# A change to a kernel

A Trainium2 kernel in raw Bass. Each change is traced through the code before it is run; then its result is given, and at the end why.

## The inputs

From the reference program:

~~~python
D_MODEL = 1024
BATCH = 1
SEQ = 512
DEPTH = 2
GRID_W = 64
CTX_LEN = 256
N_MOD = 6
NORM_EPS = 1e-6
HEAD_DIM = 64
RWKV_HEADS = 6
RWKV_W = RWKV_HEADS * HEAD_DIM
DECAY_LORA = 64
ICLR_LORA = 64
GATE_LORA = 160
GN_EPS = 64e-5
MLA_HEADS = 6
MLA_NOPE = 64
MLA_ROPE = 32
MLA_V = 64
MLA_W = MLA_HEADS * MLA_V
Q_LORA = 256
KV_LORA = 128
MLA_SCALE = (MLA_NOPE + MLA_ROPE) ** -0.5
ROPE_BASE = 10000.0
Q_BLOCK = 128
FOURIER_GROUPS = 4
FOURIER_CH = 64
FOURIER_W = FOURIER_GROUPS * FOURIER_CH
D_MIX = RWKV_W + MLA_W + FOURIER_W
IN_SIZES = (RWKV_W, RWKV_W, RWKV_W, DECAY_LORA, ICLR_LORA, GATE_LORA, Q_LORA, KV_LORA, MLA_ROPE, FOURIER_W)
D_IN = 3 * RWKV_W + DECAY_LORA + ICLR_LORA + GATE_LORA + Q_LORA + KV_LORA + MLA_ROPE + FOURIER_W
N_EXPERTS = 16
EC_CAPACITY = 2
EXPERT_FF = 1024
kernel_name = "hybrid_rwkv7_mla_fnet_ec_moe_diffusion"
~~~

The reference program's inputs, by name, type and shape:

~~~text
x: float32 [1, 512, 1024]
c: float32 [1, 1024]
ctx: float32 [1, 256, 1024]
c_ctx: float32 [1024]
w_mod: float32 [2, 1024, 6144]
b_mod: float32 [2, 6144]
g_pre_mix: float32 [2, 1024]
g_post_mix: float32 [2, 1024]
g_pre_ffn: float32 [2, 1024]
g_post_ffn: float32 [2, 1024]
w_in: float32 [2, 1024, 2112]
w_out: float32 [2, 1024, 1024]
conv_rkv: float32 [2, 3, 1152]
rwkv_w0: float32 [2, 2, 384]
rwkv_w2: float32 [2, 2, 64, 384]
rwkv_a0: float32 [2, 2, 384]
rwkv_a2: float32 [2, 2, 64, 384]
rwkv_g2: float32 [2, 160, 384]
rwkv_k_k: float32 [2, 384]
rwkv_k_a: float32 [2, 384]
rwkv_r_k: float32 [2, 6, 64]
rwkv_lnx_w: float32 [2, 384]
rwkv_lnx_b: float32 [2, 384]
mla_g_q: float32 [2, 256]
mla_w_qup: float32 [2, 256, 576]
mla_g_kv: float32 [2, 128]
mla_w_kvup: float32 [2, 128, 768]
w_fourier: float32 [2, 256, 256]
w_router: float32 [2, 1024, 16]
w_expert_gate: float32 [2, 16, 1024, 1024]
w_expert_up: float32 [2, 16, 1024, 1024]
w_expert_down: float32 [2, 16, 1024, 1024]
~~~

## The kernel

This version passes the check below. Parts that the changes do not touch are left out, as marked.

~~~python
from contextlib import ExitStack
# ... lines 2 to 7 stand in the diff
P = 128
D = 1024
KT = D // P
SEQ, CTX = 512, 256
NTOK = SEQ + CTX
NT = NTOK // P
CT_TILES = CTX // P
# ... lines 15 to 21 left out
GATE_LORA = 160
MLA_SCALE = 96.0 ** -0.5
NE = 16
FF = 1024
CAP_X = 2 * SEQ // NE
CAP_C = 2 * CTX // NE
SLOTS = CAP_X + CAP_C
DECAY = 0.6065306597126334
CH = 64
NCH = NTOK // CH
NCH_C = CTX // CH
LEVELS = 6
C_RKV, C_LORA, C_GD, C_GD2, C_QD, C_KVD, C_KR, C_F = 0, 9, 10, 11, 12, 14, 15, 16
NCHUNK_IN = 18
# ... lines 36 to 46 stand in the diff
VEC = {}
_at = 0
for _name, _n in (("b_mod", 48), ("g_pre_mix", 8), ("g_pre_ffn", 8), ("g_post_mix", 8), ("g_post_ffn", 8),
                  ("conv", 27), ("k_k", 3), ("k_a", 3), ("r_k", 3), ("a0", 6), ("g_q", 2), ("g_kv", 1)):
# ... lines 51 to 57 stand in the diff
TOP8 = 8
def hybrid_layers(nc, x_in, ctx_in, cvec, consts, dft, rope, vecs, w_mod, w_in, w_out, lora, g2w0, lnx, w_q, w_kv,
                  w_f, w_r, w_eg, w_eu, w_ed, out, debug=None):
    with ExitStack() as ctx:
        def sb(name, shape):
            return ctx.enter_context(nc.sbuf_tensor(name, shape, F32))
        sems = {}
        def sem(name):
            if name not in sems:
                sems[name] = ctx.enter_context(nc.semaphore(name))
            return sems[name]
        ring = sb("ring", [P, RING, 2048])
        X = sb("X", [P, NT, D])
        T = sb("T", [P, NT * D])
        U = sb("U", [P, 12, NTOK])
# ... lines 73 to 75 left out
        modc = sb("modc", [P, 48, 2])
        sc_mix = sb("sc_mix", [P, KT, 2])
        sc_ffn = sb("sc_ffn", [P, KT, 2])
# ... lines 79 to 84 left out
        psum = ctx.enter_context(nc.psum_tensor("psum", [P, 8, 512], F32))
# ... lines 86 to 89 left out
        ident, ones, headones = const("ident"), const("ones"), const("headones")
        tri = const("tri").rearrange("p (d k n) -> p d k n", d=2, k=3)
        upto, ident2, iota = const("upto"), const("ident2"), const("iota")
        level = const("level").rearrange("p (d j n) -> p d j n", d=2, j=LEVELS)
        def banks(b, n=1):
            return psum[:, b:b + n, :].rearrange("p b n -> p (b n)")
        def area(at, n):
            return scr[:, at:at + n]
# ... lines 98 to 100 left out
        SEQS = ((0, CTX), (CTX, NTOK))
        LIVE = (tuple(range(NT)), tuple(range(CT_TILES, NT)))
        LIVE_SUM = (0, NT, NT + NT - CT_TILES)
        def kind(t):
            return 1 if t < CT_TILES else 0
        phase = {"pe": 0, "act": 0, "dve": 0, "pool": 0}
        def meet(eng, who):
# ... lines 108 to 117 stand in the diff
        F = area(S_F, 1536).rearrange("p (c n) -> p c n", c=2)
        COS, SIN = area(S_TAB, 768), area(S_TAB + 768, 768)
        C512 = area(4608, 2048).rearrange("p (t n) -> p t n", t=4)
# ... lines 121 to 143 left out
        at = 0
# ... lines 145 to 173 left out
        GBC = [U[:, 8:12, :].rearrange("p a n -> p (a n)")[:, 1024 * s:1024 * s + 1024] for s in range(2)]
        ZN = [area(0, 1024), area(1024, 1024)]
        DG = [area(2048, 1024), area(3072, 1024)]
        XH = U[:, 0:8, :].rearrange("p a n -> p (a n)").rearrange("p (t n) -> p t n", t=NT)
        TNT = area(0, 1024).rearrange("p (k n) -> p k n", k=KT)
        WR = area(4096, 128).rearrange("p (k n) -> p k n", k=KT)
        AFF = area(4224, 96).rearrange("p (t n) -> p t n", t=NT)
        AFT = area(4320, 768)
        WORK = area(5088, 768)
        MASK = area(5856, 768)
        MASKT = area(6624, 96).rearrange("p (t n) -> p t n", t=NT)
# ... lines 185 to 200 stand in the diff
            sp.dma_start(cv[:, :, :], cvec).then_inc(sem("c_loaded"), 16)
            sp.dma_start(cst[:, :], consts).then_inc(sem("consts_loaded"), 16)
# ... lines 203 to 229 stand in the diff
            sp.wait_ge(sem("stored"), 16 * len(LIVE[1]))
        @block.gpsimd
        def _(pool):
            who = "pool"
            for l in range(DEPTH):
# ... lines 235 to 258 left out
                meet(pool, who)
                pool.dma_start(WR, w_r[l].rearrange("(k p) n -> p k n", p=P)).then_inc(sem("wr_loaded"), 16)
# ... lines 261 to 277 stand in the diff
        def _(act):
            who = "act"
            for l in range(DEPTH):
                if l == 0:
                    act.wait_ge(sem("c_loaded"), 16)
                    act.activation(cv[:, :, :], cv[:, :, :], ACT.Silu).then_inc(sem("silu_c"), 1)
                    act.wait_ge(sem("x_loaded"), 16 * NT)
                for t in range(NT):
                    act.activation(T[:, t * D:(t + 1) * D], X[:, t, :], ACT.Square, accum_out=ss[:, t:t + 1])\
# ... lines 287 to 290 left out
                for t in range(NT):
                    act.wait_ge(sem("mix_turned"), l * NT + t + 1)
                    src = banks(2 * (t % 4), 2).rearrange("p (k n) -> p k n", k=KT)
                    for k in range(KT // 2, KT):
                        ins = act.activation(TT[:, k, t * P:(t + 1) * P], src[:, k, :], ACT.Identity,
                                             bias=modc[:, k, kind(t):kind(t) + 1], scale=sc_mix[:, k, kind(t):kind(t) + 1])
                    ins.then_inc(sem("mix_out_act"), 1)
                meet(act, who)
                for c in range(C_LORA, NCHUNK_IN):
# ... lines 300 to 302 left out
                    src = banks(2 * (c % 4), 2)[:, 0:NTOK]
# ... lines 304 to 318 left out
                for t in range(NT):
                    act.wait_ge(sem("dft64_mm"), l * NT + t + 1)
                    act.activation(Y1[:, t, :], banks(t), ACT.Copy).then_inc(sem("dft64_out"), 1)
# ... lines 322 to 416 left out
                for p in range(PAIRS):
                    act.wait_ge(sem("gate_mm"), l * PAIRS + p + 1)
                    act.activation(GT[:, p, :], banks(2 * p, 2)[:, 0:NTOK], ACT.Copy).then_inc(sem("gate_out"), 1)
                meet(act, who)
                for s in range(2 - l):
                    act.wait_ge(sem("gate_bc_mm"), (0, 4)[l] + s + 1)
                    act.activation(GBC[s], banks(4 + 2 * s, 2), ACT.Copy).then_inc(sem("gate_bc"), 1)
                for i, t in enumerate(LIVE[l]):
                    N = LIVE_SUM[l] + i + 1
                    act.wait_ge(sem("out_mm"), N)
                    act.activation(DG[0], banks(2 * (i % 2), 2), ACT.Square, accum_out=ss[:, t:t + 1]).then_inc(sem("out_ss"), 1)
                    act.wait_ge(sem("out_ms"), N)
                    act.activation(rstd[:, t:t + 1], ss[:, t:t + 1], ACT.Sqrt).then_inc(sem("out_std"), 1)
                meet(act, who)
                for i, t in enumerate(LIVE[l]):
                    act.activation(XH[:, t, :], X[:, t, :], ACT.Square, accum_out=ss[:, t:t + 1]).then_inc(sem("ffn_ss"), 1)
                act.wait_ge(sem("ffn_ms"), l + 1)
                act.activation(rstd[:, 0:NT], ss[:, 0:NT], ACT.Sqrt).then_inc(sem("ffn_std"), 1)
                for i, t in enumerate(LIVE[l]):
                    N = LIVE_SUM[l] + i + 1
                    act.wait_ge(sem("ffn_turned"), N)
                    if i >= 1:
                        act.wait_ge(sem("router_mm"), N - 1)
                    src = banks(0, 2).rearrange("p (k n) -> p k n", k=KT)
                    for k in range(KT):
                        ins = act.activation(TNT[:, k, :], src[:, k, :], ACT.Identity,
                                             bias=modc[:, 24 + k, kind(t):kind(t) + 1],
                                             scale=sc_ffn[:, k, kind(t):kind(t) + 1])
                    ins.then_inc(sem("tnt_ready"), 1)
                    act.wait_ge(sem("router_max"), N)
                    act.activation(AFF[:, t, :], banks(2)[:, 0:NE], ACT.Exp, bias=rmx[:, t:t + 1],
                                   accum_out=rsm[:, t:t + 1]).then_inc(sem("router_exp"), 1)
                for s in range(2 - l):
# ... lines 450 to 465 stand in the diff
                act.wait_ge(sem("y_ms"), l + 1)
                act.activation(rstd[:, 0:NT], ss[:, 0:NT], ACT.Sqrt).then_inc(sem("ys_std"), 1)
                meet(act, who)
        @block.vector
        def _(dve):
            who = "dve"
            def mean_square(width, want, got, n0=0):
                dve.tensor_scalar(ss[:, n0:NT], ss[:, n0:NT], 1.0 / width, EPS, ALU.mult, ALU.add).then_inc(sem(want), 1)
            for l in range(DEPTH):
                dve.wait_ge(sem("mix_ss"), NT * (l + 1))
                mean_square(D, "mix_ms", None)
# ... lines 477 to 494 left out
                for t in range(NT):
# ... lines 496 to 498 left out
                    src = banks(2 * (t % 4), 2).rearrange("p (k n) -> p k n", k=KT)
# ... lines 500 to 696 left out
                    dve.wait_ge(sem("gate_out"), l * PAIRS + p + 1)
# ... lines 698 to 708 left out
                for i, t in enumerate(LIVE[l]):
                    N = LIVE_SUM[l] + i + 1
                    dve.wait_ge(sem("out_ss"), N)
                    dve.tensor_scalar(ss[:, t:t + 1], ss[:, t:t + 1], 1.0 / D, EPS, ALU.mult, ALU.add).then_inc(sem("out_ms"), 1)
                    dve.wait_ge(sem("out_std"), N)
# ... lines 714 to 720 left out
                dve.wait_ge(sem("ffn_ss"), LIVE_SUM[l + 1])
                dve.tensor_scalar(ss[:, 0:NT], ss[:, 0:NT], 1.0 / D, EPS, ALU.mult, ALU.add).then_inc(sem("ffn_ms"), 1)
# ... lines 723 to 726 left out
                for i, t in enumerate(LIVE[l]):
                    dve.tensor_scalar(XH[:, t, :], X[:, t, :], rstd[:, t:t + 1], None, ALU.mult).then_inc(sem("xh_ready"), 1)
                dve.wait_ge(sem("wr_loaded"), 16 * (l + 1))
                for i, t in enumerate(LIVE[l]):
                    N = LIVE_SUM[l] + i + 1
                    dve.wait_ge(sem("router_mm"), N)
# ... lines 733 to 735 left out
                    dve.wait_ge(sem("router_exp"), N)
                    dve.reciprocal(rsm[:, t:t + 1], rsm[:, t:t + 1])
                    dve.drain()
                    dve.tensor_scalar(AFF[:, t, :], AFF[:, t, :], rsm[:, t:t + 1], None, ALU.mult).then_inc(sem("aff_ready"), 1)
                t0 = LIVE[l][0]
# ... lines 741 to 743 left out
                for a, b, cap in (() if l else ((0, CTX, CAP_C),)) + ((CTX, NTOK, CAP_X),):
                    src = AFT
                    for r in range(cap // TOP8):
                        dve.max(TOP[0:NE, :], src[0:NE, a:b])
                        dve.drain()
                        dve.match_replace(out=WORK[0:NE, a:b], in_to_replace=TOP[0:NE, :], in_values=src[0:NE, a:b], imm_value=-1.0)
                        dve.drain()
                        src = WORK
                dve.tensor_scalar(MASK[0:NE, t0 * P:NTOK], WORK[0:NE, t0 * P:NTOK], 0.0, None, ALU.is_lt)\
                   .then_inc(sem("mask_ready"), 1)
                dve.wait_ge(sem("mask_turned"), l + 1)
                dve.tensor_copy(MASKT[:, t0:NT, :], banks(0)[:, NE * t0:NE * NT].rearrange("p (t n) -> p t n", n=NE))\
                   .then_inc(sem("maskt_ready"), 1)
# ... lines 757 to 793 stand in the diff
                dve.wait_ge(sem("ys_std"), l + 1)
                dve.reciprocal(rstd[:, 0:NT], rstd[:, 0:NT])
                dve.drain()
                for i, t in enumerate(live):
                    dve.scalar_tensor_tensor(out=YA[:, t, :], in0=YA[:, t, :], scalar=rstd[:, t:t + 1], in1=GBC[kind(t)],
                                             op0=ALU.mult, op1=ALU.mult)
                dve.drain()
                for i, t in enumerate(live):
                    dve.tensor_tensor(X[:, t, :], X[:, t, :], YA[:, t, :], ALU.add).then_inc(sem("ffn_out"), 1)
                meet(dve, who)
        @block.tensor
        def _(pe):
            who = "pe"
            def mm(dst, lhsT, rhs, start=True, stop=True):
                return pe.matmul(dst, lhsT, rhs, start=start, stop=stop)
            pe.wait_ge(sem("consts_loaded"), 16)
            pe.wait_ge(sem("silu_c"), 1)
            for l in range(DEPTH):
                g = l * LAYER_PIECES
                for j in range(MOD_PIECES):
                    piece_ready(pe, g)
                    w = ring[:, g % RING, :].rearrange("p (k n) -> p k n", k=KT)
                    for m in range(2):
                        at = 2 * (2 * j + m)
                        for k in range(KT):
                            ins = mm(banks(0)[:, at:at + 2], w[:, k, m * P:(m + 1) * P], cv[:, k, :], k == 0, k == KT - 1)
                    ins.then_inc(sem("ring_used"), 1)
# ... lines 821 to 823 left out
                for t in range(NT):
# ... lines 825 to 828 left out
                    dst = banks(2 * (t % 4), 2).rearrange("p (k n) -> p k n", k=KT)
# ... lines 830 to 849 left out
                        pe.drain().then_inc(sem("ring_used"), 1)
# ... lines 851 to 910 left out
                def turn(i):
                    nk = (CTX if units[i][1] < CT_TILES else NTOK) // P
                    pe.wait_ge(sem("p_ready"), U0 + i + 1)
                    if i >= 1:
                        pe.wait_ge(sem("pt_ready"), U0 + i)
                    for k in range(nk):
                        ins = pe.transpose(banks(4, 2)[:, k * P:(k + 1) * P], PR[i % 2][:, k * P:(k + 1) * P], ident)
                    ins.then_inc(sem("p_turned"), 1)
# ... lines 919 to 1056 left out
                    ins.then_inc(sem("gate_mm"), 1)
# ... lines 1058 to 1061 left out
                        pe.wait_ge(sem("gate_out"), l * PAIRS + p)
# ... lines 1063 to 1077 left out
                for i, t in enumerate(LIVE[l]):
                    if i >= 2:
                        pe.wait_ge(sem("out_out"), LIVE_SUM[l] + i - 1)
# ... lines 1081 to 1086 left out
                for j in range(OUT_PIECES):
                    pe.drain().then_inc(sem("ring_used"), 1)
# ... lines 1089 to 1091 left out
                for i, t in enumerate(LIVE[l]):
                    N = LIVE_SUM[l] + i + 1
                    pe.wait_ge(sem("xh_ready"), N)
                    if i >= 1:
                        pe.wait_ge(sem("tnt_ready"), N - 1)
# ... lines 1097 to 1099 left out
                    pe.wait_ge(sem("tnt_ready"), N)
                    pe.wait_ge(sem("wr_loaded"), 16 * (l + 1))
                    if i >= 1:
                        pe.wait_ge(sem("router_exp"), N - 1)
# ... lines 1104 to 1106 left out
                pe.wait_ge(sem("aff_ready"), LIVE_SUM[l + 1])
                for t in LIVE[l]:
                    ins = pe.transpose(banks(2, 2)[0:NE, t * P:(t + 1) * P], AFF[:, t, :], ident)
                ins.then_inc(sem("aff_turned"), 1)
                pe.wait_ge(sem("mask_ready"), l + 1)
                for t in LIVE[l]:
                    ins = pe.transpose(banks(0)[:, NE * t:NE * t + NE], MASK[0:NE, t * P:(t + 1) * P], ident[0:NE, 0:NE])
                ins.then_inc(sem("mask_turned"), 1)
                pe.wait_ge(sem("maskt_ready"), l + 1)
                for t in LIVE[l]:
                    first = 0 if t < CT_TILES else CT_TILES
# ... lines 1118 to 1177 stand in the diff
    i = np.arange(P)
    same = (i[:, None] // 64) == (i[None, :] // 64)
    before = [same & (i[:, None] < i[None, :]), same & (i[:, None] > i[None, :])]
    tri = [np.stack([b | np.eye(P, dtype=bool), b, b | np.eye(P, dtype=bool)]) for b in before]
    lev = []
    for b in before:
        for j in range(LEVELS):
# ... lines 1185 to 1191 stand in the diff
    def dft(n, scale):
        a = 2 * np.pi * (np.outer(np.arange(n), np.arange(n)) % n) / n
        return np.cos(a) * scale, np.sin(a) * scale
    def tiles(a):
        return a.reshape(-1, P, a.shape[1]).transpose(1, 0, 2).reshape(P, -1)
    c5, s5 = dft(SEQ, (SEQ * 64) ** -0.5)
    c2, s2 = dft(CTX, (CTX * 64) ** -0.5)
    c6, s6 = dft(64, 1.0)
    two = np.zeros((P, 2, P))
# ... lines 1201 to 1215 left out
def kernel(**inputs):
# ... lines 1217 to 1221 left out
    def cols(x):
# ... lines 1223 to 1233 left out
    w_in = np.concatenate([w[:, :, 0:o_gd + GATE_LORA], z(32), kr[:, :, swap], z(32),
                           w[:, :, o_q:o_kr], z(64), kr, z(32), w[:, :, o_f:]], 2)
# ... lines 1236 to 1257 left out
    for name, x in arrays.items():
        sent[f"{name}_dram"] = np.ascontiguousarray(x)
        args.append(nc.dram_tensor(f"{name}_dram", x.shape, F32, kind="ExternalInput").ap())
# ... lines 1261 to 1264 left out
~~~

## The check

Each version is built for the chip and then run in the instruction-level simulator with its race detector on. The run must end, and the outputs must be finite and agree with the reference within bounds. A version can fail by a data race, a semaphore race, a deadlock, NaN or inf, wrong values, a read of memory that it has not written, or a refusal by the build. The simulator fills memory that was never written with NaN and refuses most reads of bytes that still belong to an earlier tile. The race detector takes semaphore waits and drains, with what follows from them, as order. Queue order serves between TensorE's matmuls and transposes, except in the row-tile case below; on another engine it does not order a compute instruction's write after an earlier compute instruction's read, whatever the distance. It also counts as data races, when nothing orders them, two engines on one PSUM bank and 32-partition quadrant, reads included; two matmuls from different row tiles of one tiling mode into one bank and quadrant; and two Pool instructions in which different Q7 cores both read or both write the same 16 partitions, the cores being counted from each operand's start partition. A wait on an engine's compute instruction covers its earlier compute instructions. Most reads of SBUF or PSUM bytes last written under another tensor's name are refused, padding included.

## Change 1, to the kernel above

~~~diff
--- before.py
+++ after.py
@@ -2,6 +2,7 @@
 import concourse.bass as bass
 from concourse import mybir
 F32 = mybir.dt.float32
+BF16 = mybir.dt.bfloat16
 ALU = mybir.AluOpType
 ACT = mybir.ActivationFunctionType
 AX_X = mybir.AxisListType.X
@@ -36,11 +37,14 @@
 MOD_PIECES, IN_PIECES, OUT_PIECES, EX_PIECES = 24, 9, 4, 12
 HEAD_PIECES = MOD_PIECES + IN_PIECES + OUT_PIECES
 LAYER_PIECES = HEAD_PIECES + NE * EX_PIECES
-RING = 6
+RING = 4
+GROUP = 4
+GROUPS = NE // GROUP
+GROUP_PIECES = GROUP * EX_PIECES
 CONST = {}
 _at = 0
 for _name, _n in (("ident", P), ("ones", P), ("headones", P), ("tri", 2 * 3 * P), ("upto", P), ("ident2", HD),
-                  ("iota", SLOTS), ("level", 2 * LEVELS * P)):
+                  ("iota", CAP_X), ("level", 2 * LEVELS * P)):
     CONST[_name] = (_at, _at + _n)
     _at += _n
 NCONST = _at
@@ -51,7 +55,7 @@
     VEC[_name] = (_at, _at + _n)
     _at += _n
 NVEC = _at
-SCR = 15872
+SCR = 19900
 PROJ = 4608
 S_QD, S_KVD, S_KROPE, S_F = 0, 1536, 2304, 3072
 S_TAB = SCR - 1536
@@ -108,10 +112,8 @@
             phase[who] += 1
             eng.drain().then_inc(sem("phase_over"), 1)
             eng.wait_ge(sem("phase_over"), 4 * phase[who])
-        def piece_ready(eng, g, loop=0):
-            eng.wait_ge(sem(f"ring_loaded{g % RING}"), loop * (16 * EX_PIECES // RING) + 16 * (g // RING + 1))
-        def expert_piece(l, j):
-            return l * LAYER_PIECES + HEAD_PIECES + j
+        def piece_ready(eng, g, group=0):
+            eng.wait_ge(sem(f"ring_loaded{g % RING}"), group * (16 * GROUP_PIECES // RING) + 16 * (g // RING + 1))
         QD = area(S_QD, 1536).rearrange("p (c n) -> p c n", c=2)
         KVD = area(S_KVD, 768)
         KROPE = area(S_KROPE, 768)
@@ -185,16 +187,24 @@
         SLOT = area(6720, 96).rearrange("p (t n) -> p t n", t=NT)
         TOP = area(6816, 8)
         rmx, rsm = area(6824, 8), area(6832, 8)
-        SLOTE, AFFE = area(6840, 6), area(6848, 6)
-        OH = area(6856, 576).rearrange("p (t n) -> p t n", t=NT)
-        OV = area(7432, 576).rearrange("p (t n) -> p t n", t=NT)
-        OVT = area(8008, 768)
-        SCB = area(8776, 768).rearrange("p (k n) -> p k n", k=KT)
-        BIB = area(9544, 768).rearrange("p (k n) -> p k n", k=KT)
-        XST = area(10312, 768).rearrange("p (k n) -> p k n", k=KT)
-        HG = area(11080, 1024)
-        HT = area(12104, 768).rearrange("p (k n) -> p k n", k=KT)
-        OE = area(12872, 1024)
+        SLOT_OWN = area(6840, 24).rearrange("p (t e) -> p t e", t=NT)
+        AFF_OWN = area(6864, 24).rearrange("p (t e) -> p t e", t=NT)
+        SLOT_NXT = area(6888, 24).rearrange("p (t e) -> p t e", t=NT)
+        OHX = area(6912, 1024).rearrange("p (t e n) -> p t e n", t=4, e=GROUP)
+        OHC = area(7936, 256).rearrange("p (t e n) -> p t e n", t=2, e=GROUP)
+        OVX = area(8192, 1024).rearrange("p (t e n) -> p t e n", t=4, e=GROUP)
+        OVC = area(9216, 256).rearrange("p (t e n) -> p t e n", t=2, e=GROUP)
+        OVTX = area(9472, 1024).rearrange("p (u n) -> p u n", u=2)
+        OVTC = area(10496, 256)
+        XSF = [area(10752 + 384 * i, 384) for i in range(2)]
+        XSH, XSL = [area(11520 + 1536 * i, 1536).bitcast(BF16).rearrange("p (k e n) -> p k e n", k=KT, e=GROUP)
+                    for i in range(2)]
+        HTH, HTL = [area(14592 + 384 * i, 384).bitcast(BF16).rearrange("p (k n) -> p k n", k=KT) for i in range(2)]
+        OEX = area(0, 2048).rearrange("p (u n) -> p u n", u=2)
+        OEC = area(2048, 1024)
+        HG = U[:, 8:12, :].rearrange("p a n -> p (a n)")[:, 2048:3072]
+        WH = [area(15360 + 1024 * i, 1024).bitcast(BF16) for i in range(2)]
+        WL = [area(17408 + 1024 * i, 1024).bitcast(BF16) for i in range(2)]
         block = ctx.enter_context(nc.Block())
         @block.sync
         def _(sp):
@@ -203,27 +213,45 @@
             for t in range(NT):
                 src = ctx_in[t * P:(t + 1) * P, :] if t < CT_TILES else x_in[(t - CT_TILES) * P:(t - CT_TILES + 1) * P, :]
                 sp.dma_start(X[:, t, :], src).then_inc(sem("x_loaded"), 16)
-            def load(g, src, k, n, loop=0):
-                if g >= RING:
-                    sp.wait_ge(sem("ring_used"), loop * EX_PIECES + g - RING + 1)
+            def load(g, src, k, n, group=0):
                 dst = ring[:, g % RING, 0:k * n].rearrange("p (k n) -> p k n", k=k)
                 sp.dma_start(dst, src).then_inc(sem(f"ring_loaded{g % RING}"), 16)
+            def load_expert(l, i, group):
+                g = l * LAYER_PIECES + HEAD_PIECES + i
+                e, j = (i % GROUP_PIECES) // EX_PIECES, i % EX_PIECES
+                first = l * NE + GROUP * (i // GROUP_PIECES) + e
+                at = bass.ds(group * GROUP + first, 1)
+                w = (w_eg, w_eu, w_ed)[j // 4]
+                src = w[at, :, :].rearrange("e (k p) n -> p (e k) n", p=P)
+                if j < 8:
+                    load(g, src[:, :, 256 * (j % 4):256 * (j % 4) + 256], KT, 256)
+                else:
+                    load(g, src[:, 2 * (j - 8):2 * (j - 8) + 2, :], 2, D)
             for l in range(DEPTH):
-                g = l * LAYER_PIECES
-                for j in range(MOD_PIECES):
-                    load(g, w_mod[l].rearrange("(k p) n -> p k n", p=P)[:, :, 256 * j:256 * j + 256], KT, 256)
-                    g += 1
-                for j in range(IN_PIECES):
-                    load(g, w_in[l].rearrange("(k p) n -> p k n", p=P)[:, :, 256 * j:256 * j + 256], KT, 256)
-                    g += 1
-                for j in range(OUT_PIECES):
-                    load(g, w_out[l].rearrange("(k p) n -> p k n", p=P)[:, 2 * j:2 * j + 2, :], 2, D)
-                    g += 1
-                with sp.Fori(0, NE) as e:
-                    for j in range(EX_PIECES):
-                        w = (w_eg, w_eu, w_ed)[j // 4]
-                        src = w[bass.ds(e + l * NE, 1), :, :].rearrange("e (k p) n -> p (e k) n", p=P)
-                        load(g + j, src[:, 2 * (j % 4):2 * (j % 4) + 2, :], 2, D, loop=e)
+                for j in range(HEAD_PIECES):
+                    if j >= RING:
+                        sp.wait_ge(sem("ring_used"), l * HEAD_PIECES + j - RING + 1)
+                    elif l:
+                        sp.wait_ge(sem("w_low"), l * NE * EX_PIECES - RING + j + 1)
+                    g = l * LAYER_PIECES + j
+                    if j < MOD_PIECES:
+                        load(g, w_mod[l].rearrange("(k p) n -> p k n", p=P)[:, :, 256 * j:256 * j + 256], KT, 256)
+                    elif j < MOD_PIECES + IN_PIECES:
+                        i = j - MOD_PIECES
+                        load(g, w_in[l].rearrange("(k p) n -> p k n", p=P)[:, :, 256 * i:256 * i + 256], KT, 256)
+                    else:
+                        i = j - MOD_PIECES - IN_PIECES
+                        load(g, w_out[l].rearrange("(k p) n -> p k n", p=P)[:, 2 * i:2 * i + 2, :], 2, D)
+                for i in range(RING):
+                    sp.wait_ge(sem("ring_used"), (l + 1) * HEAD_PIECES - RING + i + 1)
+                    load_expert(l, i, 0)
+                with sp.Fori(0, GROUPS - 1) as group:
+                    for i in range(GROUP_PIECES):
+                        sp.wait_ge(sem("w_low"), group * GROUP_PIECES + (l * NE * EX_PIECES + i + 1))
+                        load_expert(l, i + RING, group)
+                for i in range(GROUP_PIECES - RING):
+                    sp.wait_ge(sem("w_low"), (GROUPS - 1) * GROUP_PIECES + (l * NE * EX_PIECES + i + 1))
+                    load_expert(l, i + RING, GROUPS - 1)
             for i, t in enumerate(LIVE[1]):
                 sp.wait_ge(sem("ffn_out"), LIVE_SUM[1] + i + 1)
                 sp.dma_start(out[(t - CT_TILES) * P:(t - CT_TILES + 1) * P, :], X[:, t, :]).then_inc(sem("stored"), 16)
@@ -261,17 +289,35 @@
                 pool.memset(T[:, :], 0.0)
                 pool.wait_ge(sem("wr_loaded"), 16 * (l + 1))
                 meet(pool, who)
-                tiles = LIVE[l]
-                t0, n = tiles[0], len(tiles)
-                with pool.Fori(0, NE) as e:
-                    pool.wait_ge(sem("onehot_used"), e + l * (NE + 1) + 1)
-                    pool.tensor_copy(SLOTE[:, t0:NT], SLOT[:, t0:NT, bass.ds(e, 1)].rearrange("p t o -> p (t o)"))
-                    pool.tensor_copy(AFFE[:, t0:NT], AFF[:, t0:NT, bass.ds(e, 1)].rearrange("p t o -> p (t o)"))
+                def one_hot(t, e, slots, x, c, aff=None):
+                    col = slots[:, t, e:e + 1]
+                    dst = c[:, t, e, :] if t < CT_TILES else x[:, t - CT_TILES, e, :]
+                    src = iota[:, 0:CAP_C] if t < CT_TILES else iota
+                    if aff is None:
+                        return pool.tensor_scalar(dst, src, col, None, ALU.is_equal)
+                    return pool.tensor_scalar(dst, src, col, aff[:, t, e:e + 1], ALU.is_equal, ALU.mult)
+                def one_hots_to_gather(group):
+                    pool.wait_ge(sem("oh_used"), group + l * (GROUPS + 1) + 1)
+                    pool.tensor_copy(SLOT_NXT[:, LIVE[l][0]:NT, :], SLOT[:, LIVE[l][0]:NT, bass.ds(group * GROUP, GROUP)])
                     pool.drain()
-                    for t in tiles:
-                        pool.tensor_scalar(OH[:, t, :], iota, SLOTE[:, t:t + 1], None, ALU.is_equal)
-                        pool.tensor_scalar(OV[:, t, :], iota, SLOTE[:, t:t + 1], AFFE[:, t:t + 1], ALU.is_equal, ALU.mult)
-                    pool.drain().then_inc(sem("onehot_ready"), 1)
+                    for t in LIVE[l]:
+                        for e in range(GROUP):
+                            one_hot(t, e, SLOT_NXT, OHX, OHC)
+                    pool.drain().then_inc(sem("oh_ready"), 1)
+                def one_hots_to_scatter(group):
+                    pool.wait_ge(sem("ov_used"), group + l * (GROUPS + 1) + 1)
+                    pool.tensor_copy(SLOT_OWN[:, LIVE[l][0]:NT, :], SLOT[:, LIVE[l][0]:NT, bass.ds(group * GROUP, GROUP)])
+                    pool.tensor_copy(AFF_OWN[:, LIVE[l][0]:NT, :], AFF[:, LIVE[l][0]:NT, bass.ds(group * GROUP, GROUP)])
+                    pool.drain()
+                    for t in LIVE[l]:
+                        for e in range(GROUP):
+                            one_hot(t, e, SLOT_OWN, OVX, OVC, AFF_OWN)
+                    pool.drain().then_inc(sem("ov_ready"), 1)
+                one_hots_to_gather(0)
+                with pool.Fori(0, GROUPS - 1) as group:
+                    one_hots_to_scatter(group)
+                    one_hots_to_gather(group + 1)
+                one_hots_to_scatter(GROUPS - 1)
                 meet(pool, who)
                 meet(pool, who)
         @block.scalar
@@ -450,16 +496,62 @@
                     act.wait_ge(sem("gate_bc_mm"), (2, 5)[l] + s + 1)
                     act.activation(GBC[s], banks(4 + 2 * s, 2), ACT.Copy).then_inc(sem("gate_bc"), 1)
                 meet(act, who)
-                with act.Fori(0, NE) as e:
-                    k = e + l * NE + 1
-                    act.wait_ge(sem("ovt_mm"), k)
-                    act.activation(OVT[0:SLOTS, :], banks(6, 2)[0:SLOTS, 0:NTOK], ACT.Copy).then_inc(sem("ovt_ready"), 1)
-                    for h in range(2):
-                        act.wait_ge(sem("gate_up_mm"), k)
-                        ins = act.activation(HG[0:SLOTS, 512 * h:512 * h + 512], banks(2 + h)[0:SLOTS, :], ACT.Silu)
-                        ins.then_inc(sem("silu_ready"), 1)
-                    act.wait_ge(sem("down_mm"), k)
-                    act.activation(OE[0:SLOTS, :], banks(2, 2)[0:SLOTS, :], ACT.Copy).then_inc(sem("oe_ready"), 1)
+                sl = SLOTS if l == 0 else CAP_X
+                def gathered(group):
+                    for k in range(KT):
+                        N = group * KT + (l * GROUPS * KT + k + 1)
+                        act.wait_ge(sem("gather_mm"), N)
+                        act.wait_ge(sem("xs_split"), N)
+                        for s in range(2 - l):
+                            a, b = (0, 256) if s == 0 else (256, 384)
+                            ins = act.activation(XSF[k % 2][:, a:b], banks(6 + k % 2)[:, a:b], ACT.Identity,
+                                                 bias=modc[:, 24 + k, s:s + 1], scale=sc_ffn[:, k, s:s + 1])
+                        ins.then_inc(sem("xs_ready"), 1)
+                def rows_out(group, e):
+                    act.wait_ge(sem("down_mm"), group * GROUP + (l * NE + e + 1))
+                    if e == 0:
+                        act.wait_ge(sem("oe_used"), group + (l * (GROUPS + 1) + 1))
+                    ins = act.activation(OEX[64 * (e % 2):64 * (e % 2) + 64, e // 2, :], banks(0, 2)[0:CAP_X, :], ACT.Copy)
+                    if l == 0:
+                        ins = act.activation(OEC[32 * e:32 * e + 32, :], banks(0, 2)[CAP_X:SLOTS, :], ACT.Copy)
+                    ins.then_inc(sem("oe_ready"), 1)
+                def group_body(group):
+                    def high(i):
+                        n = group * GROUP_PIECES + (l * NE * EX_PIECES + i + 1)
+                        piece_ready(act, l * LAYER_PIECES + HEAD_PIECES + i, group)
+                        act.wait_ge(sem("w_used"), n)
+                        act.activation(WH[i % 2], ring[:, (l * LAYER_PIECES + HEAD_PIECES + i) % RING, :], ACT.Copy)\
+                           .then_inc(sem("w_high"), 1)
+                    def silu(e, h):
+                        act.wait_ge(sem("gate_mm"), group * (2 * GROUP) + (2 * l * NE + 2 * e + h + 1))
+                        act.activation(HG[0:sl, 512 * h:512 * h + 512], banks(2 + h)[0:sl, :], ACT.Silu)\
+                           .then_inc(sem("silu_ready"), 1)
+                    for e in range(GROUP):
+                        i = e * EX_PIECES
+                        high(i)
+                        high(i + 1)
+                        if e:
+                            rows_out(group, e - 1)
+                        if e == 1:
+                            act.wait_ge(sem("ovtx_mm"), group + (l * GROUPS + 1))
+                            act.activation(OVTX, psum[:, 6:8, :], ACT.Copy).then_inc(sem("ovt_ready"), 1)
+                        if e == 2 and l == 0:
+                            act.wait_ge(sem("ovtc_mm"), group + 1)
+                            act.activation(OVTC, banks(6)[:, 0:CTX], ACT.Copy).then_inc(sem("ovt_ready"), 1)
+                        high(i + 2)
+                        high(i + 3)
+                        silu(e, 0)
+                        high(i + 4)
+                        high(i + 5)
+                        silu(e, 1)
+                        for j in range(6, EX_PIECES):
+                            high(i + j)
+                    rows_out(group, GROUP - 1)
+                gathered(0)
+                with act.Fori(0, GROUPS - 1) as group:
+                    group_body(group)
+                    gathered(group + 1)
+                group_body(GROUPS - 1)
                 meet(act, who)
                 for i, t in enumerate(LIVE[l]):
                     act.activation(XH[:, t, :], YA[:, t, :], ACT.Square, accum_out=ss[:, t:t + 1]).then_inc(sem("y_ss"), 1)
@@ -757,37 +849,75 @@
                 dve.wait_ge(sem("count_mm"), l + 1)
                 for t in LIVE[l]:
                     dve.scalar_tensor_tensor(out=SLOT[:, t, :], in0=banks(1)[:, NE * t:NE * t + NE],
-                                             scalar=float(CAP_X * kind(t)), in1=MASKT[:, t, :], op0=ALU.add, op1=ALU.mult)
+                                             scalar=0.0, in1=MASKT[:, t, :], op0=ALU.add, op1=ALU.mult)
                 dve.drain()
                 dve.tensor_scalar(SLOT[:, t0:NT, :], SLOT[:, t0:NT, :], 1.0, None, ALU.subtract)
-                for s, a, b in ((0, 0, CAP_X), (1, CAP_X, SLOTS)):
-                    dve.tensor_copy(SCB[:, :, a:b], sc_ffn[:, :, s:s + 1].to_broadcast([P, KT, b - a]))
-                    dve.tensor_copy(BIB[:, :, a:b], modc[:, 24:32, s:s + 1].to_broadcast([P, KT, b - a]))
                 meet(dve, who)
                 live = LIVE[l]
-                with dve.Fori(0, NE) as e:
-                    k = e + l * NE + 1
-                    dve.wait_ge(sem("gather_mm"), k)
-                    src = psum[:, 0:2, 0:4 * SLOTS].rearrange("p b (k n) -> p b k n", k=4)
-                    dst = XST.rearrange("p (b k) n -> p b k n", b=2)
-                    for b in range(2):
-                        dve.tensor_tensor(dst[:, b], src[:, b], SCB[:, 4 * b:4 * b + 4, :], ALU.mult)
-                    dve.drain()
-                    dve.tensor_tensor(XST, XST, BIB, ALU.add).then_inc(sem("xst_ready"), 1)
-                    for h in range(2):
-                        dve.wait_ge(sem("silu_ready"), e * 2 + (2 * NE * l + h + 1))
-                        hg = HG[0:SLOTS, 512 * h:512 * h + 512]
-                        dve.tensor_tensor(hg, hg, banks(4 + h)[0:SLOTS, :], ALU.mult).then_inc(sem("hidden_ready"), 1)
-                    dve.wait_ge(sem("ht_mm"), k)
-                    for b in range(2):
-                        ins = dve.tensor_copy(HT.rearrange("p (b k) n -> p b k n", b=2)[:, b], src[:, b])
-                    ins.then_inc(sem("ht_ready"), 1)
+                sl = SLOTS if l == 0 else CAP_X
+                def gathered(group):
+                    for k in range(KT):
+                        dve.wait_ge(sem("xs_ready"), group * KT + (l * GROUPS * KT + k + 1))
+                        parts = [(XSF[k % 2][:, 0:256].rearrange("p (e n) -> p e n", e=GROUP), 0, CAP_X)]
+                        if l == 0:
+                            parts.append((XSF[k % 2][:, 256:384].rearrange("p (e n) -> p e n", e=GROUP), CAP_X, SLOTS))
+                        for src, a, b in parts:
+                            dve.tensor_copy(XSH[:, k, :, a:b], src)
+                        dve.drain()
+                        for src, a, b in parts:
+                            ins = dve.tensor_tensor(XSL[:, k, :, a:b], src, XSH[:, k, :, a:b], ALU.subtract)
+                        ins.then_inc(sem("xs_split"), 1)
+                def group_body(group):
+                    def low(i):
+                        dve.wait_ge(sem("w_high"), group * GROUP_PIECES + (l * NE * EX_PIECES + i + 1))
+                        dve.tensor_tensor(WL[i % 2], ring[:, (l * LAYER_PIECES + HEAD_PIECES + i) % RING, :], WH[i % 2],
+                                          ALU.subtract).then_inc(sem("w_low"), 1)
+                    def hidden(e, j):
+                        if j % 2 == 0:
+                            dve.wait_ge(sem("silu_ready"), group * (2 * GROUP) + (2 * l * NE + 2 * e + j // 2 + 1))
+                        dve.wait_ge(sem("up_mm"), group * (4 * GROUP) + (4 * l * NE + 4 * e + j + 1))
+                        hg = HG[0:sl, 256 * j:256 * j + 256]
+                        dve.tensor_tensor(hg, hg, banks(4 + j % 2)[0:sl, 256 * (j // 2):256 * (j // 2) + 256], ALU.mult)\
+                           .then_inc(sem("hidden_ready"), 1)
+                    def turned(e, j):
+                        dve.wait_ge(sem("ht_mm"), group * (4 * GROUP) + (4 * l * NE + 4 * e + j + 1))
+                        src = banks(6 + j % 2)[:, 0:2 * SLOTS].rearrange("p (k n) -> p k n", k=2)[:, :, 0:sl]
+                        dve.tensor_copy(HTH[:, 2 * j:2 * j + 2, 0:sl], src)
+                        dve.drain()
+                        dve.tensor_tensor(HTL[:, 2 * j:2 * j + 2, 0:sl], src, HTH[:, 2 * j:2 * j + 2, 0:sl], ALU.subtract)\
+                           .then_inc(sem("ht_ready"), 1)
+                    for e in range(GROUP):
+                        i = e * EX_PIECES
+                        for j in range(6):
+                            low(i + j)
+                        hidden(e, 0)
+                        low(i + 6)
+                        hidden(e, 1)
+                        turned(e, 0)
+                        low(i + 7)
+                        hidden(e, 2)
+                        turned(e, 1)
+                        low(i + 8)
+                        hidden(e, 3)
+                        turned(e, 2)
+                        low(i + 9)
+                        low(i + 10)
+                        turned(e, 3)
+                        low(i + 11)
+                def sums(group):
                     for i, t in enumerate(live):
                         for h in range(2):
                             m = 2 * i + h
-                            dve.wait_ge(sem("scatter_mm"), e * (2 * len(live)) + (2 * NE * LIVE_SUM[l] + m + 1))
+                            dve.wait_ge(sem("scatter_mm"), group * (2 * len(live)) + (2 * GROUPS * LIVE_SUM[l] + m + 1))
                             ya = YA[:, t, 512 * h:512 * h + 512]
-                            dve.tensor_tensor(ya, ya, banks(4 + m % 2), ALU.add).then_inc(sem("scatter_out"), 1)
+                            dve.tensor_tensor(ya, ya, banks(2 + m % 4), ALU.add).then_inc(sem("scatter_out"), 1)
+                gathered(0)
+                with dve.Fori(0, GROUPS - 1) as group:
+                    group_body(group)
+                    gathered(group + 1)
+                    sums(group)
+                group_body(GROUPS - 1)
+                sums(GROUPS - 1)
                 meet(dve, who)
                 dve.wait_ge(sem("y_ss"), LIVE_SUM[l + 1])
                 dve.tensor_scalar(ss[:, 0:NT], ss[:, 0:NT], 1.0 / D, EPS, ALU.mult, ALU.add).then_inc(sem("y_ms"), 1)
@@ -1118,60 +1248,118 @@
                     for u in range(first, t + 1):
                         ins = mm(banks(1)[:, NE * t:NE * t + NE], upto if u == t else ones, MASKT[:, u, :], u == first, u == t)
                 ins.then_inc(sem("count_mm"), 1)
-                pe.nop().then_inc(sem("onehot_used"), 1)
+                for name, n in (("oh_used", 1), ("ov_used", 1), ("oe_used", 1), ("w_used", 2 - 2 * l), ("xs_split", 2 - 2 * l)):
+                    for _ in range(n):
+                        pe.nop().then_inc(sem(name), 1)
                 meet(pe, who)
                 live = LIVE[l]
-                with pe.Fori(0, NE) as e:
-                    k1 = e + l * NE + 1
-                    pe.wait_ge(sem("onehot_ready"), k1)
+                sl = SLOTS if l == 0 else CAP_X
+                def gather(group):
+                    pe.wait_ge(sem("oh_ready"), group + (l * GROUPS + 1))
                     for k in range(KT):
-                        dst = psum[:, k // 4, (k % 4) * SLOTS:(k % 4 + 1) * SLOTS]
-                        for t in live:
-                            ins = mm(dst, XH[:, t, k * P:(k + 1) * P], OH[:, t, :], t == live[0], t == live[-1])
-                    ins.then_inc(sem("gather_mm"), 1)
-                    for t in live:
-                        ins = pe.transpose(banks(6, 2)[0:SLOTS, t * P:(t + 1) * P], OV[:, t, :], ident)
-                    ins.then_inc(sem("ovt_mm"), 1)
-                    pe.drain().then_inc(sem("onehot_used"), 1)
-                    pe.wait_ge(sem("xst_ready"), k1)
-                    for j in range(8):
-                        gj = g + j
-                        piece_ready(pe, gj, loop=e)
-                        w = ring[:, gj % RING, :].rearrange("p (k n) -> p k n", k=2)
-                        for kk in range(2):
-                            k = 2 * (j % 4) + kk
+                        N = group * KT + (l * GROUPS * KT + k + 1)
+                        if k >= 2:
+                            pe.wait_ge(sem("xs_ready"), N - 2)
+                        for t in range(CT_TILES, NT):
+                            ins = mm(banks(6 + k % 2)[:, 0:256], XH[:, t, k * P:(k + 1) * P],
+                                     OHX[:, t - CT_TILES].rearrange("p e n -> p (e n)"), t == CT_TILES, t == NT - 1)
+                        if l == 0:
+                            for t in range(CT_TILES):
+                                ins = mm(banks(6 + k % 2)[:, 256:384], XH[:, t, k * P:(k + 1) * P],
+                                         OHC[:, t].rearrange("p e n -> p (e n)"), t == 0, t == CT_TILES - 1)
+                        ins.then_inc(sem("gather_mm"), 1)
+                    pe.drain().then_inc(sem("oh_used"), 1)
+                def group_body(group):
+                    def piece(i):
+                        pe.wait_ge(sem("w_low"), group * GROUP_PIECES + (l * NE * EX_PIECES + i + 1))
+                    def into(dst, i, j, e):
+                        piece(i)
+                        wh, wl = [w[i % 2].rearrange("p (k n) -> p k n", k=KT) for w in (WH, WL)]
+                        for k in range(KT):
+                            mm(dst, XSH[:, k, e, 0:sl], wh[:, k, :], k == 0, False)
+                            mm(dst, XSH[:, k, e, 0:sl], wl[:, k, :], False, False)
+                            ins = mm(dst, XSL[:, k, e, 0:sl], wh[:, k, :], False, k == KT - 1)
+                        ins.then_inc(sem("w_used"), 1)
+                    def turn(e, j):
+                        pe.wait_ge(sem("hidden_ready"), group * (4 * GROUP) + (4 * l * NE + 4 * e + j + 1))
+                        if j >= 2:
+                            pe.wait_ge(sem("ht_ready"), group * (4 * GROUP) + (4 * l * NE + 4 * e + j - 1))
+                        for c in range(2):
+                            ins = pe.transpose(banks(6 + j % 2)[:, c * SLOTS:c * SLOTS + sl],
+                                               HG[0:sl, (2 * j + c) * P:(2 * j + c + 1) * P], ident[0:sl, 0:sl])
+                        ins.then_inc(sem("ht_mm"), 1)
+                    def down(i, j, e):
+                        piece(i)
+                        pe.wait_ge(sem("ht_ready"), group * (4 * GROUP) + (4 * l * NE + 4 * e + j + 1))
+                        wh, wl = [w[i % 2].rearrange("p (k n) -> p k n", k=2) for w in (WH, WL)]
+                        for c in range(2):
+                            k = 2 * j + c
                             for h in range(2):
-                                ins = mm(banks(2 + 2 * (j // 4) + h)[0:SLOTS, :], XST[:, k, :], w[:, kk, 512 * h:512 * h + 512],
-                                         k == 0, k == KT - 1)
-                        ins.then_inc(sem("ring_used"), 1)
-                    pe.drain().then_inc(sem("gate_up_mm"), 1)
-                    for h in range(2):
-                        pe.wait_ge(sem("hidden_ready"), e * 2 + (2 * NE * l + h + 1))
-                        for k in range(4 * h, 4 * h + 4):
-                            ins = pe.transpose(psum[:, k // 4, (k % 4) * SLOTS:(k % 4 + 1) * SLOTS],
-                                               HG[0:SLOTS, k * P:(k + 1) * P], ident[0:SLOTS, 0:SLOTS])
-                    ins.then_inc(sem("ht_mm"), 1)
-                    pe.wait_ge(sem("ht_ready"), k1)
-                    for j in range(8, 12):
-                        gj = g + j
-                        piece_ready(pe, gj, loop=e)
-                        w = ring[:, gj % RING, :].rearrange("p (k n) -> p k n", k=2)
-                        for kk in range(2):
-                            k = 2 * (j % 4) + kk
-                            for h in range(2):
-                                ins = mm(banks(2 + h)[0:SLOTS, :], HT[:, k, :], w[:, kk, 512 * h:512 * h + 512], k == 0, k == KT - 1)
-                        ins.then_inc(sem("ring_used"), 1)
-                    pe.drain().then_inc(sem("down_mm"), 1)
-                    pe.wait_ge(sem("oe_ready"), k1)
-                    pe.wait_ge(sem("ovt_ready"), k1)
+                                dst, cols = banks(h)[0:sl, :], slice(512 * h, 512 * h + 512)
+                                mm(dst, HTH[:, k, 0:sl], wh[:, c, cols], k == 0, False)
+                                mm(dst, HTH[:, k, 0:sl], wl[:, c, cols], False, False)
+                                ins = mm(dst, HTL[:, k, 0:sl], wh[:, c, cols], False, k == KT - 1)
+                        ins.then_inc(sem("w_used"), 1)
+                    for e in range(GROUP):
+                        i = e * EX_PIECES
+                        if e == 1:
+                            pe.wait_ge(sem("ov_ready"), group + (l * GROUPS + 1))
+                            for u in range(2):
+                                for t in range(4):
+                                    ins = pe.transpose(banks(6 + u)[:, t * P:(t + 1) * P],
+                                                       OVX[:, t, 2 * u:2 * u + 2, :].rearrange("p e n -> p (e n)"), ident)
+                            ins.then_inc(sem("ovtx_mm"), 1)
+                            pe.wait_ge(sem("ovt_ready"), group * (2 - l) + (l * 2 * GROUPS + 1))
+                        if e == 2 and l == 0:
+                            for t in range(CT_TILES):
+                                ins = pe.transpose(banks(6)[:, t * P:(t + 1) * P], OVC[:, t].rearrange("p e n -> p (e n)"), ident)
+                            ins.then_inc(sem("ovtc_mm"), 1)
+                            pe.wait_ge(sem("ovt_ready"), group * 2 + 2)
+                        if e == 2:
+                            pe.drain().then_inc(sem("ov_used"), 1)
+                        for j in range(4):
+                            into(banks(2 + j // 2)[0:sl, 256 * (j % 2):256 * (j % 2) + 256], i + j, j, e)
+                            if j % 2:
+                                pe.drain().then_inc(sem("gate_mm"), 1)
+                        for j in range(4):
+                            if j >= 2:
+                                pe.wait_ge(sem("hidden_ready"), group * (4 * GROUP) + (4 * l * NE + 4 * e + j - 1))
+                            into(banks(4 + j % 2)[0:sl, 256 * (j // 2):256 * (j // 2) + 256], i + 4 + j, j, e)
+                            pe.drain().then_inc(sem("up_mm"), 1)
+                            if j:
+                                turn(e, j - 1)
+                        if e:
+                            pe.wait_ge(sem("oe_ready"), group * GROUP + (l * NE + e))
+                        down(i + 8, 0, e)
+                        down(i + 9, 1, e)
+                        turn(e, 3)
+                        down(i + 10, 2, e)
+                        down(i + 11, 3, e)
+                        pe.drain().then_inc(sem("down_mm"), 1)
+                def scatter(group):
+                    pe.wait_ge(sem("oe_ready"), group * GROUP + (l * NE + GROUP))
                     for i, t in enumerate(live):
                         for h in range(2):
                             m = 2 * i + h
-                            if m >= 2:
-                                pe.wait_ge(sem("scatter_out"), e * (2 * len(live)) + (2 * NE * LIVE_SUM[l] + m - 1))
-                            mm(banks(4 + m % 2), OVT[0:SLOTS, t * P:(t + 1) * P], OE[0:SLOTS, 512 * h:512 * h + 512])\
-                                .then_inc(sem("scatter_mm"), 1)
-                    pe.wait_ge(sem("scatter_out"), e * (2 * len(live)) + (2 * NE * LIVE_SUM[l] + 2 * len(live)))
+                            if m >= 4:
+                                pe.wait_ge(sem("scatter_out"), group * (2 * len(live)) + (2 * GROUPS * LIVE_SUM[l] + m - 3))
+                            cols = slice(512 * h, 512 * h + 512)
+                            if t < CT_TILES:
+                                ins = mm(banks(2 + m % 4), OVTC[:, t * P:(t + 1) * P], OEC[:, cols])
+                            else:
+                                for u in range(2):
+                                    ins = mm(banks(2 + m % 4), OVTX[:, u, (t - CT_TILES) * P:(t - CT_TILES + 1) * P],
+                                             OEX[:, u, cols], u == 0, u == 1)
+                            ins.then_inc(sem("scatter_mm"), 1)
+                    pe.drain().then_inc(sem("oe_used"), 1)
+                    pe.wait_ge(sem("scatter_out"), group * (2 * len(live)) + (2 * GROUPS * LIVE_SUM[l] + 2 * len(live)))
+                gather(0)
+                with pe.Fori(0, GROUPS - 1) as group:
+                    group_body(group)
+                    gather(group + 1)
+                    scatter(group)
+                group_body(GROUPS - 1)
+                scatter(GROUPS - 1)
                 meet(pe, who)
                 meet(pe, who)
 def shape_constants(np):
@@ -1185,7 +1373,7 @@
             m = 2 ** j
             lev.append(b & (i[:, None] // (2 * m) == i[None, :] // (2 * m)) & (i[:, None] // m != i[None, :] // m))
     cols = [np.eye(P), np.ones((P, P)), same, np.concatenate([t.transpose(1, 0, 2).reshape(P, -1) for t in tri], 1),
-            i[:, None] <= i[None, :], np.tile(np.eye(64), (2, 1)), np.tile(np.arange(SLOTS), (P, 1)),
+            i[:, None] <= i[None, :], np.tile(np.eye(64), (2, 1)), np.tile(np.arange(CAP_X), (P, 1)),
             np.stack(lev).transpose(1, 0, 2).reshape(P, -1)]
     consts = np.concatenate([np.asarray(c, np.float32) for c in cols], 1)
     assert consts.shape == (P, NCONST)
~~~

### Trace

1. Hunks in order.
   - BF16 is named. RING goes 6 to 4; GROUP=4, GROUPS=4, GROUP_PIECES=48. Const `iota` shrinks from 96 to 64 columns. SCR goes 15872 to 19900, so S_TAB moves to 18364.
   - `piece_ready` steps 192 per group.
   - The expert scratch map is new; HG moves into U.
   - SP splits head and expert loads; expert slots are freed by `w_low`.
   - Pool builds one-hots per group of four experts (`oh_*`, `ov_*`).
   - ACT has `gathered`, `high`, `silu`, `rows_out` and the OVT copies.
   - DVE has SLOT from 0 for both kinds, plus `gathered`, `low`, `hidden`, `turned`, `sums`.
   - PE has seeding nops, `gather`, `into`, `turn`, `down`, `scatter`.
   - Host `iota` has 64 columns.

2. Space. Ring falls by 2·2048·4 = 16384 bytes, scr rises by 4028·4 = 16112, and consts fall by 128. The net is 400 bytes less, so the passing version's fit carries over.

3. Scratch map. SLOT_NXT ends at 6912, OHX 7936, OHC 8192, OVX 9216, OVC 9472, OVTX 10496, OVTC 10752, XSF 11520, XSH/XSL 14592 (1536 words = 3072 bf16 = 8·4·96), HTH/HTL 15360, WH 17408, WL 19456. No two overlap. OEX and OEC use 0..3072, below WR at 4096, and the earlier TNT/DG users are behind `meet`. HG is words 2048..3072 of `U[:, 8:12, :]`, after GBC's 2048. WL does cover part of COS/SIN at 18364. Does layer 1 read tables spoilt there? The table load is in left-out lines (235 to 258 or others); the point stays open and is not guessed at.

4. Ring, first trips. Expert piece 0 of layer 0 is g=37, slot 1. SP waits `ring_used` ≥ 37-4+0+1 = 34, so g=33 is consumed. PE increments `ring_used` 37 times a layer. The four out pieces are released together, and four slots hold g=33..36, so RING=4 suffices there.

5. Ring, middle and last. Group 1, i=0 loads local piece 4 after `w_low` ≥ 49, so piece 48 has been split and its slot is free. The final loop runs i=0..43 and loads pieces 4..47 of group 3. Weight index: i+4=48 gives first = GROUP·1 + 0, the next group's first expert. Layer 1's j=0 is g=229 and waits `w_low` ≥ 189, i.e. g=225, same slot. `piece_ready` adds 192 = 12 loads·16 per group, which matches.

6. WH/WL reuse. Two nops seed `w_used`; `high(2)` needs 3, meaning PE has used piece 0. PE used it after `w_low` 1, so DVE's reads are over too. WL's rewrite follows `w_high`, which follows the same wait. Layer 1 piece 0 needs 193 = 2+191, so piece 190 is used. Both parities close.

7. Could the nops make a semaphore race? `xs_split` is incremented by PE and then DVE. The nops precede PE's `meet`, and DVE's increments follow it, so the order is fixed. `oh_used`, `ov_used`, `oe_used` total 5 in layer 0 and each wait uses l·5+1 = 6 in layer 1.

8. Deadlock inside an expert. ACT reaches `high(5)` after piece 3; `silu(e,1)` needs the second `gate_mm`, given after piece 3. DVE runs low 0..5, then `hidden(0)` needs `up_mm` 1, from piece 4. `low(6)` needs `high(6)`, which needs piece 4 used. PE's `turn(0)` follows piece 5 and `hidden(0)`. `turned(0)` precedes `low(7)`; `high(7)` needs piece 5. `turn(1)` follows piece 6 and `hidden(1)`; `turned(1)` precedes `low(8)`. Piece 8 needs `ht_ready` 1, and piece 9 `ht_ready` 2. `low(10)` needs piece 8 used, already possible. `turn(3)` needs `ht_ready` 2; `turned(3)` precedes `low(11)`, which needs piece 9. No cycle.

9. Deadlock at e=1. PE waits `ov_ready`, then `ovt_ready`. ACT reaches its copy after `high(12)` and `high(13)` (pieces 10 and 11 used) and `rows_out(0)` (`down_mm` given): all in PE's past. Pool builds the scatter one-hots before waiting for the next `oh_used`. Count: group·2+1, then +2 in layer 0; 9+group in layer 1. Consistent.

10. PSUM, gate and up. Gate halves share bank 2 or 3, but one group ends before the next `start`; the Trainium skill's PSUM page says the clear touches bits, not data. Up j=2 writes bank 4 only after `hidden_ready` for j=0; j=3 likewise for bank 5. The next expert's banks 4 and 5 follow `turn(2)` and `turn(3)`, which waited hidden 3 and 4; hidden j=2 also implies `silu(e,1)` left bank 3.

11. PSUM, banks 6/7 and 0/1. `turn` j≥2 waits `ht_ready` j-1; j=0,1 of the next expert follow `down` of pieces 10 and 11, which waited for turned 2 and 3. OVT transposes are followed by PE's wait for the copy. Banks 0/1: `down` for e≥1 waits `oe_ready` e; for e=0 `scatter` of the group before waited all four. `gather` k≥2 waits `xs_ready` N-2. No two engines meet on a bank here.

12. Does `into` know that XSH and XSL are written, having no wait on `xs_split`? Its `piece(i)` waits `w_low`; DVE issues `low(0)` after `gathered`, and a wait on an engine's compute instruction covers its earlier compute instructions. The overwrite for group+1 follows `xs_ready`, hence `gather_mm`, hence all of PE's reads. DVE's own earlier XSH read is inside the chain `xs_split` → ACT → `xs_ready`.

13. HTH rewrite at the next expert waits `ht_mm`, issued after the last `down`. HTL subtracts after `dve.drain()`. HG's next `silu` follows `gate_mm`, a PE drain after the turns. OEX is guarded by `oe_used`, OVTX by `ovtx_mm`, the Pool tiles by drains and by `oh_used` or `ov_used`.

14. `scatter`: m≥4 waits m-3, so m-4 has been summed from the same bank of 2..5. Base 2·4·6 = 48 equals layer 0's four groups of 12. The final wait frees banks 2..5 for the next group.

15. Operands. ACT moves PSUM partitions 0..63 to 0 or 64, and 64..95 to 32·e: starts on quadrants. DVE takes one PSUM input at most, and its SBUF pairs start at partition 0. Pool touches SBUF only, from partition 0, two fp32 pointer scalars. PSUM writes come from PE alone.

16. Values. SLOT is count·mask-1, ctx 0..31 and x 0..63, matching `iota[:, 0:CAP_C]` and `iota`. OVX columns (e,n) for u hold experts 2u and 2u+1; OEX puts e at partition 64·(e%2), column e//2: equal. OVTC and OEC both use 32·e+n. Up piece j fills HG columns 256j and `turn` takes 2j, 2j+1. Three products drop low·low, about 2^-16 relative or less, and accumulate in fp32.

17. Layer 1 reads only `0:sl` = 64 of XSH, HTH and HG, all written in that layer, and OEC/OVTC are skipped. Nothing unwritten is read.

18. Weighing. No fault follows from the printed lines. The riskiest new access is PE's read of XSH through `w_low` alone, closed by DVE's order of `gathered` before `low(0)`. What remains is the unseen reload of COS/SIN under WL, with rounding and builder acceptance of `bitcast` as lesser doubts. The forecast is a pass.

Verdict before the run: it passes the check (chance of passing: 77 in 100).

### Result

The version failed with a data race.

~~~text
PsumBankConflict: PSUM bank conflict (core 0): Activation READ(psum) and the earlier PE WRITE(psum) both use PSUM bank 0, partitions 0-31, and nothing orders them: the earlier instruction is PE instruction #11652 and engine Activation is only synchronized with PE instructions through #11651.
Prior Instruction I-14992 :  PE Matmult wait:S[phase_over]>=76 out=[dt.float32@psum_set:[[4096, 128], [1, 512]]] in=[dt.float32@U_set+7680:[[9216, 128], [1, 512]], dt.float32@scr_set+768:[[19900, 128], [1, 128]]] start_tensor_calc=True stop_tensor_calc=False tile_size=(128, 128) tile_position=(0, 0) 
Current Instruction I-3155 : ACT Activation wait:S[gate_mm]>=4 out=[dt.float32@scr_set+6528:[[19900, 128], [1, 768]]] in=[dt.float32@psum_set:[[4096, 128], [1, 768]], 0, 1, 0] func=ActivationFunctionType.Copy  update:S[gate_out]++1
~~~

## Trying a fix

The message sets ACT's Copy of 768 columns from bank 0, under `gate_mm` >= 4, against PE Matmult I-14992 into bank 0; ACT is synchronized with PE only through #11651, one before. That Copy is the gate copy, waiting `l * PAIRS + p + 1`: 4 means l=1, p=0, PAIRS=3. The change's expert code reuses `gate_mm`: `pe.drain().then_inc(sem("gate_mm"), 1)` adds two per expert, 32 in layer 0. With the first 3 the count is 35, so layer 1's wait passes before its product is made. `silu` is also undercounted by 3 in layer 0, hidden there because `high(3)` and `high(5)` wait `w_used` for pieces 1 and 3. A repair needs separate counters; renaming the expert pair keeps both sums. `gate_up_mm`, whose users the change removed, is free.

~~~diff
--- before.py
+++ after.py
@@ -524,5 +524,5 @@
                            .then_inc(sem("w_high"), 1)
                     def silu(e, h):
-                        act.wait_ge(sem("gate_mm"), group * (2 * GROUP) + (2 * l * NE + 2 * e + h + 1))
+                        act.wait_ge(sem("gate_up_mm"), group * (2 * GROUP) + (2 * l * NE + 2 * e + h + 1))
                         act.activation(HG[0:sl, 512 * h:512 * h + 512], banks(2 + h)[0:sl, :], ACT.Silu)\
                            .then_inc(sem("silu_ready"), 1)
@@ -1321,5 +1321,5 @@
                             into(banks(2 + j // 2)[0:sl, 256 * (j % 2):256 * (j % 2) + 256], i + j, j, e)
                             if j % 2:
-                                pe.drain().then_inc(sem("gate_mm"), 1)
+                                pe.drain().then_inc(sem("gate_up_mm"), 1)
                         for j in range(4):
                             if j >= 2:
~~~

With its own counter, `gate_mm` gains only PAIRS a layer, so layer 1's wait for 4 names its own product. `gate_up_mm` gains 8 per group and 32 per layer, as `silu` counts from zero; each wait's drain precedes anything PE needs from that `silu`, so no deadlock follows. One semaphore name is added. The remaining risk is what the stopped run had not yet checked: the rest of layer 1 after its gate product, and the values, with them the rotary tables under `WL`, whose reload is not printed. Chance of passing: 83 in 100.

The patched version passed the check.

The run confirms that the expert code's reuse of `gate_mm` was the fault and that the split counters pass; the patched version was not run on a chip. The patch cures the fault: each wait again counts its own increments, and no overlap or part of the change is given up. That `gate_up_mm` is free of other users and that `gate_mm` gains only PAIRS a layer rest partly on left-out lines; the pass agrees. Separate counters are not the only repair: one shared count would serve too if each wait's constant added in the other pair's increments, since PE makes all of them in program order. The printed lines show no other place to mend.

## Why change 1 failed

The deciding rule is code arithmetic: `sem()` returns the existing semaphore for a known name, and a `wait_ge` on a running count is met by any increments, whichever product they announce. Before the change the separate name `gate_up_mm` protected the copy into `GT`.

A chip can be harmed too: the Trainium skill's PSUM page says that such overlap on one bank and quadrant raises `PSUM_COLLISION` and that colliding readers mostly get wrong data. An early read without overlap would copy values that are not the gate product.

The trace in hindsight. No step asked whether the name `gate_mm` was already in use. Step 1 did not list it, and step 7 asked about shared increments only for the nop-seeded semaphores. Step 8 says "`silu(e,1)` needs the second `gate_mm`", assuming a count from zero.

Step 13's "HG's next `silu` follows `gate_mm`, a PE drain after the turns" is false in the same way: the count runs at least 3 ahead, so that wait can pass before the earlier expert's turns. The order that step 13 wanted still stands for another reason. For each expert the `w_used` waits in `high(i + 3)` and `high(i + 5)` put its pieces 0 and 1, then 2 and 3, before the two `silu` reads, and on PE these pieces come after the earlier expert's turns. This likely explains why the report is not about `silu`. In the patched version the semaphore wait gives that order by itself.

The printed `act.wait_ge(sem("gate_mm"), l * PAIRS + p + 1)` and `ins.then_inc(sem("gate_mm"), 1)` showed the collision beforehand: a search for each newly used name in the unchanged lines was enough. Step 18's "No fault follows from the printed lines" is therefore false, and its pass rested on that omission.

To carry over. When a change renames or adds a counting semaphore in a kernel that fetches semaphores by name, search the unchanged code for that name and add up all its increments over every layer before trusting a wait's constant.
